# A change to a kernel

A Trainium2 kernel in raw Bass. Each change is traced through the code before it is run; then its result is given, and at the end why.

## The inputs

From the reference program:

~~~python
D_MODEL = 1024
BATCH = 1
SEQ = 1024
DEPTH = 1
DEC_BATCH = 8
DEC_SEQ = 1
PAST_LEN = 8192
PAGE_SIZE = 128
D_POOL = D_MODEL // 2
D_MLSTM = D_MODEL - D_POOL
POOL_WINDOWS = (2, 4, 8, 16)
POOL_GROUPS = len(POOL_WINDOWS)
POOL_GC = D_POOL // POOL_GROUPS
POOL_BUF = max(POOL_WINDOWS) - 1
NH = 4
DH = D_MLSTM // NH
MLSTM_CHUNK = 64
D_FF = 4 * D_MODEL
IN_DIM = D_POOL + 4 * D_MLSTM + 2 * NH
ALPHA = (2.0 * DEPTH) ** 0.25
BETA = (8.0 * DEPTH) ** -0.25
LN_EPS = 1e-5
kernel_name = "hymba_pool_mlstm_deepnorm_step"
_drawn_inputs = setup_inputs
def setup_inputs(seed: int = 0) -> dict:
    key = jax.random.key(seed)
    ks = jax.random.split(key, 24)
    nrm = jax.random.normal
    f32 = jnp.float32
    x_prompt = nrm(ks[0], (BATCH, SEQ, D_MODEL), f32)
    x_sample = nrm(ks[1], (DEC_BATCH, DEC_SEQ, D_MODEL), f32)
    state_pool = nrm(ks[2], (DEPTH, DEC_BATCH, POOL_BUF, D_POOL), f32)
    state_C = 0.5 * nrm(ks[3], (DEPTH, DEC_BATCH, NH, DH, DH), f32)
    state_n = 0.5 * nrm(ks[4], (DEPTH, DEC_BATCH, NH, DH), f32)
    state_m = nrm(ks[5], (DEPTH, DEC_BATCH, NH), f32)
    w_in = nrm(ks[6], (DEPTH, D_MODEL, IN_DIM), f32) * D_MODEL ** -0.5
    i_bias = 0.1 * nrm(ks[7], (DEPTH, NH), f32)
    f_bias = jnp.broadcast_to(jnp.linspace(3.0, 6.0, NH, dtype=f32), (DEPTH, NH)) + 0.1 * nrm(ks[8], (DEPTH, NH), f32)
    b_gate = jnp.concatenate([i_bias, f_bias], axis=-1)
    w_pool = nrm(ks[9], (DEPTH, POOL_GROUPS, POOL_GC, POOL_GC), f32) * POOL_GC ** -0.5
    pool_scale = 1.0 + 0.02 * nrm(ks[10], (DEPTH, D_POOL), f32)
    w_out = nrm(ks[11], (DEPTH, D_MODEL, D_MODEL), f32) * (D_MODEL ** -0.5) * BETA
    ln1_g = 1.0 + 0.02 * nrm(ks[12], (DEPTH, D_MODEL), f32)
    ln1_b = 0.02 * nrm(ks[13], (DEPTH, D_MODEL), f32)
    w_ff1 = nrm(ks[14], (DEPTH, D_MODEL, D_FF), f32) * D_MODEL ** -0.5
    b_ff1 = 0.02 * nrm(ks[15], (DEPTH, D_FF), f32)
    w_ff2 = nrm(ks[16], (DEPTH, D_FF, D_MODEL), f32) * (D_FF ** -0.5) * BETA
    b_ff2 = 0.02 * nrm(ks[17], (DEPTH, D_MODEL), f32)
    ln2_g = 1.0 + 0.02 * nrm(ks[18], (DEPTH, D_MODEL), f32)
    ln2_b = 0.02 * nrm(ks[19], (DEPTH, D_MODEL), f32)
    return {"x_prompt": x_prompt, "x_sample": x_sample,
            "state_pool": state_pool, "state_C": state_C, "state_n": state_n, "state_m": state_m,
            "w_in": w_in, "b_gate": b_gate, "w_pool": w_pool, "pool_scale": pool_scale,
            "w_out": w_out, "ln1_g": ln1_g, "ln1_b": ln1_b, "w_ff1": w_ff1, "b_ff1": b_ff1,
            "w_ff2": w_ff2, "b_ff2": b_ff2, "ln2_g": ln2_g, "ln2_b": ln2_b}
def setup_inputs(seed=0):
    import zlib
    import numpy as np
    out = dict(_drawn_inputs(seed))
    spreads = {}
    factors = {'pool_scale': 21.752,
     'ln1_g': 2.777,
     'b_ff1': 4.704,
     'b_ff2': 18.593,
     'ln2_g': 8.333,
     'ln2_b': 8.223,
     'ln1_b': 6.832}
    for name, (base, spread) in spreads.items():
        noise = np.random.default_rng([zlib.crc32(name.encode()), seed]).standard_normal(out[name].shape)
        drawn = base * np.exp(spread * noise) if base else spread * noise
        out[name] = jnp.asarray(drawn.astype(out[name].dtype))
    for name, factor in factors.items():
        out[name] = (out[name] * factor).astype(out[name].dtype)
    return out
~~~

## The kernel

This version passes the check below. Parts that the changes do not touch are left out, as marked.

~~~python
from contextlib import ExitStack
import concourse.bass as bass
from concourse import mybir
F32, F32R = mybir.dt.float32, mybir.dt.float32r
ACT = mybir.ActivationFunctionType
ALU = mybir.AluOpType
AX = mybir.AxisListType
P = 128
SEQ, NS = 1024, 8
D = 1024
KC = D // P
NT = SEQ + NS
# ... lines 13 to 19 left out
FG = 512
NG = DFF // FG
HALF = NT // 2
# ... lines 23 to 31 left out
TAIL_A, TAIL_B = 4 * P, 6 * P + NS
L2T = [(P * t, P) for t in range(5)] + [(6 * P, NS), (5 * P, P), (TAIL_B, P), (TAIL_B + P, P)]
XT = [(P * t, P) for t in range(SEQ // P)] + [(SEQ, NS)]
# ... lines 35 to 41 left out
N_PROJ = N_GATE + 6 * len(PROJ)
N_OUT = N_PROJ + NBLK * KC
GATE_ROWS = 100
PAIRS = NCH // 2
def build_layer(nc, a):
    ctx = ExitStack()
    with ctx:
# ... lines 49 to 65 left out
        Y = at("y_acc", [P, KC, NT], o_r1)
# ... lines 67 to 83 left out
        HL = at("h_lo", [P, FG // P, NT], o_xl, F32R)
        HH = at("h_hi", [P, FG // P, NT], o_xh, F32R)
# ... lines 86 to 89 left out
        DR = [at(f"d_raw{x}", [P, 4, 512], o_raw + 8192 * x) for x in range(9)]
        DL = [at(f"d_lo{x}", [P, 4, 512], o_raw + 8192 * x, F32R) for x in range(9)]
# ... lines 92 to 128 left out
        LNT = at("ln_stats", [P, 3, 20], o_end)
        IDN = put("identity", [P, P])
# ... lines 131 to 169 left out
        OUT = [at(f"out{x}", [P, D], o_raw + 6 * 8192 + 4096 * x) for x in range(3)]
        GB = at("ln2_gb", [P, 2, D], o_raw + 6 * 8192 + 12288)
        UN = at("u_nat", [P, 4 * P], R["state_qC"] + 32)
        NN = at("n_nat", [P, P], R["u_nat"])
        two = [ctx.enter_context(nc.psum_tensor(f"bank{i}", [P, 2, 512], F32)) for i in range(4)]
        bank = [two[i // 2][:, i % 2, :] for i in range(8)]
        PA, PC, PD = [two[2], two[0]], two[3], two[1]
        B_, S_, T_, D_, N_ = bank[3:8]
        def sem(name):
            return ctx.enter_context(nc.semaphore(name))
# ... lines 180 to 232 left out
        l2_pool, l2_last = sem("l2_pool"), sem("l2_last")
        gb_in, l2_T, l2_stats, l2_numbers, l2_sqrt, l2_norm, l2_g, l2_b = (
            sem("gb_in"), sem("l2_T"), sem("l2_stats"), sem("l2_numbers"), sem("l2_sqrt"), sem("l2_norm"), sem("l2_g"), sem("l2_b"))
        out_done = [sem(f"out_done{i}") for i in range(3)]
# ... lines 237 to 241 left out
        def halves(ap):
            return ap.rearrange("p (i n) -> p i n", i=2)
# ... lines 244 to 315 left out
        def quarter(u, x):
# ... lines 317 to 327 left out
        def blk(b):
            return slice(BLK * b, BLK * (b + 1))
# ... lines 330 to 333 left out
        hs_v = nc.dram_tensor("h_first", (FG // P, P, NT), F32, kind="Internal").ap().rearrange("c p n -> p c n")
        ops_v = nc.dram_tensor("h_ops", (NOP, NSU, P, HALF), F32, kind="Internal").ap().rearrange("x u p n -> x p u n")
        w2q_v = w2_v[:, 4:32, :].rearrange("p (u e) n -> p u e n", e=2)
        W2R, W2L, W2H = [DR[0], DR[5]], [DL[0], DL[5]], [DL[1], DL[3]]
        G1, B1, B2, PS, BF = 0, 8, 16, 24, 28
        n0T = CST[:, 60:92].rearrange("p (b h) -> p h b", h=NH)
        pr, sa = slice(0, SEQ), slice(SEQ, NT)
# ... lines 341 to 352 left out
        def token_dma(eng, tile, dram_p, dram_s, t, to_sbuf, s, tiles=TILES):
            t0, n = tiles[t]
            np_ = min(n, SEQ - t0)
            parts = [(tile[0:np_, :], dram_p[0, t0:t0 + np_, :])]
# ... lines 357 to 363 left out
        def load_x(eng, t):
            t0, n = XT[t]
            eng.dma_start(XNAT[0:n, t, :], a["x_prompt"][0, t0:t0 + n, :] if t0 < SEQ else a["x_sample"][:, 0, :]).then_inc(x_in[t], 16)
# ... lines 367 to 372 left out
        def pair(p):
            h, j = p // PAIRS, p % PAIRS
            return h, j, slice(2 * P * j, 2 * P * (j + 1))
        def gap_pair(u, i):
            gap = 6 * (u - 3) + i
            return (gap % 3, gap // 3) if gap >= 0 else (None, None)
        UCH = {(9, 0): 3, (9, 1): 2, (10, 0): 1, (10, 1): 0}
        ROW_PAD, ROW_INV, ROW_M, ROW_NEGM, ROW_Z, ROW_A, ROW_W, ROW_RX = 1, 2, 6, 7, 8, 9, 10, 11
        NPAIR = NH * PAIRS
        L2_BANK = (6, 0, 6, 0, 6, 4, 0, 2, 6)
        L2_READY = (1, 2, 3, 4, 5, 6, 8, 9, 11)
# ... lines 384 to 389 stand in the diff
            return bank[3 + (m + 1) % 3][:, 0:(TAIL_A, TAIL_B - TAIL_A)[m // 8]]
        @block.sync
        def _(sp):
            for t in range(3):
                load_x(sp, t)
            with nc.allow_non_contiguous_dma(reason="eight gate columns"):
                sp.dma_start(wslot(RAW, 0)[:, :, 0:2 * NH], w_in_v[:, :, 2560:2568]).then_inc(raw_in[0], 16)
            for t in range(3, len(XT)):
                load_x(sp, t)
            def load_rows(d):
                h, t0 = d // 2, 4 * P * (d % 2)
# ... lines 401 to 406 left out
                for g in range(2):
                    sp.dma_start(BR[:, d % 2, g, :], rows_d[g, h:h + 1, t0:t0 + 4 * P].to_broadcast([P, 4 * P])).then_inc(bc_in[d % 2], 16)
# ... lines 409 to 497 left out
            def load_w(g, x, dst):
                p0, n = GROUPS[g]
                cols = slice(512 * (x in (A21, A22)), 512 * (x in (A21, A22)) + 512)
# ... lines 501 to 540 left out
            for t in range(1, NOP * len(GROUPS)):
# ... lines 542 to 562 left out
                    sp.dma_start(W2R[1][:, :, :], w2_v[:, 0:4, 512:1024]).then_inc(w2_in[1], 16)
                elif i in (5, 6) and not more:
                    cs = slice(HALF * (i - 5), HALF * (i - 4))
                    if i == 5:
                        sp.wait_ge(hc_out[0], 32)
                        sp.wait_ge(hc_out[1], 16)
                    sp.dma_start(HR[:, :, cs], hs_v[:, :, cs]).then_inc(h_in[i - 5], 16)
# ... lines 570 to 579 stand in the diff
            G.memset(IDN[:, :], 0.0).then_inc(pool_step, 1)
            pool.wait_ge(pool_step, 1)
            G.affine_select(out=IDN[:, :], in_=IDN[:, :], compare_op=ALU.not_equal, fill=1.0, base=0,
                            pattern=[[-1, P]], channel_multiplier=1).then_inc(consts, 1)
            G.memset(ONES[:, :], 1.0).then_inc(consts, 1)
            G.memset(VA[:, :, DH:DH + 1], 1.0).then_inc(consts, 1)
            r = 0
# ... lines 587 to 597 left out
            G.memset(RC[:, :], 0.0).then_inc(consts, 1)
            G.memset(TN[0:NH, :], 1.0).then_inc(pool_step, 1)
            pool.wait_ge(pool_step, 2)
            G.memset(TN[0:NH, pr].rearrange("h (c t) -> h c t", t=P)[:, :, 0:1], 0.0).then_inc(consts, 1)
            pool.dma_start(a["pool_s"][0, :, 0:NBUF - 1, :], a["state_pool"][0, :, 1:NBUF, :]).then_inc(outs, 16)
            def keep(h, js):
                for j in js:
                    pool.wait_ge(gemm_read, N_GATE + 12 * h + (4, 6, 10)[j])
                    G.tensor_copy(in_rows(SM[:, j, :, :])[:, h, :] if j == 1 else SM[:, j, h, :],
                                  QKV[h % 2][:, j, sa]).then_inc(smp_kept, 1)
            def mask(p):
                pool.wait_ge(E_ready, 2 * (p + 1))
                G.affine_select(out=E[:, :, :], in_=E[:, :, :], compare_op=ALU.is_ge, fill=0.0, base=0,
# ... lines 611 to 688 left out
            for i, name in enumerate(("ln2_g", "ln2_b")):
                pool.dma_start(GB[:, i, :], a[name][0:1, :].to_broadcast([P, D])).then_inc(gb_in, 16)
            pool.wait_ge(gb_in, 32)
            for t, (t0, n) in enumerate(L2T[:8]):
                if t < N_NORMED:
                    pool.wait_ge(l2_norm, 2 * t + 2)
                    G.tensor_tensor(OUT[t % 3][0:n, :], OUT[t % 3][0:n, :], GB[0:n, 0, :], ALU.mult).then_inc(l2_pool, 1)
                    pool.wait_ge(l2_pool, t + 1)
# ... lines 697 to 702 stand in the diff
        @block.scalar
        def _(act):
            A = nc.scalar.activation
            def split_hi(u):
                act.wait_ge(raw_in[u % 2], RAW_AT[u])
                if u >= 2:
# ... lines 709 to 719 left out
            for s in range(2 * len(XT)):
                t0, n = XT[s // 2]
                act.wait_ge(xT_ready, s + 1)
                A(XH[:, 4 * (s % 2):4 * (s % 2) + 4, t0:t0 + n],
                  bank[3 + s % 4][:, :].rearrange("p (k n) -> p k n", k=4)[:, :, 0:n], ACT.Copy).then_inc(x_hi, 1)
# ... lines 725 to 730 left out
            def gate_low(b):
                act.wait_ge(gemm_done, b + 1)
                A(GL[0:NH + 1, 0, blk(b)], bank[b][64:64 + NH + 1, 0:BLK], ACT.Copy)
                A(GL[0:NH, 1, blk(b)], bank[b][96:96 + NH, 0:BLK], ACT.Copy).then_inc(x_hi, 1)
# ... lines 735 to 745 left out
            def evac(u, i):
# ... lines 747 to 750 left out
                src = bank[n % 3][:, 0:BLK]
                if kind == "U":
                    A(Y[:, UCH[u, f], blk(b)], src, ACT.Copy).then_inc(gemm_read, 1)
# ... lines 754 to 759 left out
                else:
                    A(Y[:, 4 + j, blk(b)], src, ACT.Sigmoid).then_inc(gemm_read, 1)
# ... lines 762 to 812 left out
            def seven(u):
# ... lines 814 to 819 left out
                def part(i):
# ... lines 821 to 840 left out
                A(by_k(place(WH, u, 3)), quarter(u, 2), ACT.Copy).then_inc(ps_hi, 1)
                act.wait_ge(gemm_done, n0 + 1)
                copy(0, 2, bank[3])
                A(by_k(place(WH, u, 1)), quarter(u, 3), ACT.Copy).then_inc(ps_hi, 1)
# ... lines 845 to 884 left out
            def cat_hi_part(b, heads):
# ... lines 886 to 896 left out
                A(XH[:, ks, blk(b)], Y[:, ks, blk(b)], ACT.Copy).then_inc(cat_hi, 1)
            for u in range(1, U_OUT):
# ... lines 899 to 905 left out
                for i in range(3 if u == 1 else 0, 6):
# ... lines 907 to 918 left out
                    part, p = gap_pair(u, i)
# ... lines 920 to 928 left out
            for i, g in enumerate((3, 2, 1, 0)):
                for b in range(NBLK):
                    act.wait_ge(mixed, 3 * i + b + 1)
                    A(Y[:, g, blk(b)], bank[b][:, 0:BLK], ACT.Copy, scale=CST[:, PS + g:PS + g + 1]).then_inc(mixed_read, 1)
# ... lines 933 to 952 left out
            def square(b, m0, m1):
# ... lines 954 to 959 left out
                A(SQ[:, m0:m1, :], Y[:, m0:m1, blk(b)], ACT.Square).then_inc(squared, 1)
# ... lines 961 to 965 left out
            def x1_half(b, h):
# ... lines 967 to 972 left out
                A(XH[:, ks, blk(b)], Y[:, ks, blk(b)], ACT.Copy).then_inc(x1_hi, 1)
# ... lines 974 to 991 left out
            def hidden(i):
# ... lines 993 to 996 left out
                A(hc(b)[:, c, :], bank[n % 3][:, 0:BLK], ACT.Relu, bias=CST[:, BF + c:BF + c + 1]).then_inc(gemm_read, 1)
# ... lines 998 to 1005 left out
            def up_unit(j, r, first=False, last=False):
# ... lines 1007 to 1010 left out
                A(halves(TMP[:, 0, :]), pair_sum(PA[r]), ACT.Copy).then_inc(up_copied, 1)
# ... lines 1012 to 1021 left out
                A(halves(TMP[:, 1, :]), pair_sum(PA[r]), ACT.Copy).then_inc(up_copied, 1)
# ... lines 1023 to 1027 left out
                A(halves(TMP[:, 0, :]), pair_sum(PD), ACT.Copy).then_inc(up_copied, 1)
# ... lines 1029 to 1046 left out
                A(halves(HT[:, 1, 0:HALF]), pair_sum(PA[r]), ACT.Relu, bias=SMALL[:, 5 + 2 * r:6 + 2 * r]).then_inc(up_copied, 1)
# ... lines 1048 to 1067 left out
            def z_copy(t, m):
                if (t, m) in copy_no:
                    act.wait_ge(dn_done, 4 * t + m + 1)
                    A(halves(Z[:, Z_OF[t % NOP], m, :]), pair_sum(PM[m]), ACT.Copy).then_inc(z_copied, 1)
# ... lines 1072 to 1092 left out
            up_unit(0, 0, first=True)
# ... lines 1094 to 1100 left out
            for t in range(NOP * len(GROUPS)):
# ... lines 1102 to 1117 left out
                if t == NOP * len(GROUPS) - 4:
                    act.wait_ge(w2_in[0], 16)
                    A(W2H[0][:, :, :], W2R[0][:, :, :], ACT.Copy).then_inc(w2_hi, 1)
                elif t == NOP * len(GROUPS) - 2:
                    act.wait_ge(w2_in[1], 16)
                    A(W2H[1][:, :, :], W2R[1][:, :, :], ACT.Copy).then_inc(w2_hi, 1)
            for x in range(2):
                cs = slice(HALF * x, HALF * (x + 1))
                act.wait_ge(h_in[x], 16)
                A(HH[:, :, cs], HR[:, :, cs], ACT.Copy).then_inc(h_hi, 1)
            def l2_root(t):
                n, q = L2T[t][1], t % 3
                act.wait_ge(l2_stats, 2 * t + 2)
                A(LNT[0:n, q, 15:16], LNT[0:n, q, 13:14], ACT.Sqrt, bias=EPSC[0:n, :]).then_inc(l2_sqrt, 1)
            def l2_normed(t):
                n, q = L2T[t][1], t % 3
                act.wait_ge(l2_numbers, 2 * t + 2)
                if t >= 3:
                    act.wait_ge(out_done[t % 3], 16 * (t // 3))
# ... lines 1137 to 1149 stand in the diff
                for o in range(4 * half, 4 * half + 4):
                    ins = A(Y[:, o, tail_cols(2)], Y[:, o, tail_cols(2)], ACT.Identity, bias=CST[:, B2 + o:B2 + o + 1])
                ins.then_inc(y_biased, 1)
            add_bias(0)
            add_bias(1)
            for t in range(N_NORMED):
                l2_root(t)
                l2_normed(t)
            for t in range(N_NORMED, 8):
# ... lines 1159 to 1169 stand in the diff
            stt = V.scalar_tensor_tensor
            def split_lo(u):
                dve.wait_ge(hi_done, u + 1)
                if u == 0:
                    raw, hi, lo = wslot(RAW, 0), gslot(WH).bitcast(F32), gslot(WH)
                    V.tensor_tensor(lo[:, :, 64:64 + NH], raw[:, :, 0:NH], hi[:, :, 0:NH], ALU.subtract)
                    V.tensor_tensor(lo[:, :, 96:96 + NH], raw[:, :, NH:2 * NH], hi[:, :, 32:32 + NH],
# ... lines 1177 to 1194 left out
            for s in range(2 * len(XT)):
                t0, n = XT[s // 2]
                ks = slice(4 * (s % 2), 4 * (s % 2) + 4)
                dve.wait_ge(x_hi, s + 1)
                V.tensor_tensor(XL[:, ks, t0:t0 + n],
                                bank[3 + s % 4][:, :].rearrange("p (k n) -> p k n", k=4)[:, :, 0:n],
                                XH[:, ks, t0:t0 + n].bitcast(F32), ALU.subtract).then_inc(x_lo, 1)
                if s == 5:
                    split_lo(0)
            def first_unit_lo(f):
                dve.wait_ge((x_hi, hi_done)[f], (2 * len(XT) + 1, 2)[f])
                cs = slice(P * f, P * (f + 1))
                V.tensor_tensor(wslot(WL, 1)[:, :, cs], wslot(RAW, 1)[:, :, cs], wslot(WH, 1)[:, :, cs].bitcast(F32),
                                ALU.subtract).then_inc((x_lo, lo_done)[f], 1)
            def gate_rows(b):
                dve.wait_ge(x_hi, 2 * len(XT) + 2 + b)
                stt(TF[0:NH, blk(b)], bank[b][32:32 + NH, 0:BLK], SMALL[0:NH, 1:2], GL[0:NH, 1, blk(b)], ALU.add, ALU.add)
                stt(TI[0:NH, blk(b)], bank[b][0:NH, 0:BLK], SMALL[0:NH, 0:1], GL[0:NH, 0, blk(b)], ALU.add, ALU.add)\
# ... lines 1213 to 1222 left out
            row(stt(TF[0:NH, :], TF[0:NH, :], 0.0, TZ[0:NH, :], ALU.min, ALU.subtract))
# ... lines 1224 to 1226 left out
            V.tensor_tensor_scan(TBS[0:NH, pr], TN[0:NH, pr], TF[0:NH, pr], 0.0, ALU.mult, ALU.add)
# ... lines 1228 to 1232 left out
            V.tensor_copy(SMALL[0:NH, 40:49], TM[0:NH, SEQ - 1:NT])
# ... lines 1234 to 1251 left out
            for i, (g, src) in enumerate(((1, last_of_chunk), (1, of_samples), (2, of_samples), (3, of_samples))):
                onehot = IDN[:, 32 * g:32 * g + NH].rearrange("p (h o) -> p h o", o=1).to_broadcast([P, NH, NS])
                ins = V.tensor_tensor(ST[:, i, :, :], src.to_broadcast([P, NH, NS]), onehot, ALU.mult)
# ... lines 1255 to 1263 left out
            def gate_h(p):
                h, j, cs = pair(p)
                dve.wait_ge(s_ready, p + 2)
                V.tensor_tensor(Y[:, 4 + h, cs], S_[:, 256:512], Y[:, 4 + h, cs], ALU.mult).then_inc(y_ready, 1)
            def att1(p):
                h, j, cs = pair(p)
# ... lines 1270 to 1274 left out
                V.tensor_tensor(QI[:, :, :].rearrange("p i n -> p (i n)"), QKV[h % 2][:, 0, cs], row_slice(p, 1),
                                ALU.mult).then_inc(qi_ready, 1)
                dve.wait_ge(v_ready, p + 1)
                V.tensor_tensor(KW[:, :, :], T_[:, 0:256].rearrange("p (i n) -> p i n", i=2),
                                COLS[:, 2 * j:2 * j + 2, 2, h:h + 1].to_broadcast([P, 2, P]), ALU.mult).then_inc(kw_ready, 1)
                dve.wait_ge(s_ready, p + 1)
                dve.wait_ge(Em_ready, p + 1)
                V.tensor_tensor(PT[:, :, :].rearrange("p i n -> p (i n)"), S_[:, 0:256],
                                E[:, :, :].rearrange("p i n -> p (i n)"), ALU.mult).then_inc(P_ready, 1)
                if p:
                    gate_h(p - 1)
            def att2(p):
                h, j, _ = pair(p)
                dve.wait_ge(dC_ready, p + 1)
                for i in range(2):
# ... lines 1290 to 1293 left out
                    else:
# ... lines 1295 to 1297 left out
                        stt(new, old, BC[:, 0, h, c:c + 1], d, ALU.mult, ALU.add).then_inc(C_ready, 1)
            def att3(p):
# ... lines 1300 to 1304 left out
                stt(SMALL[:, 34:36], den, -1.0, SMALL[:, 32:34], ALU.mult, ALU.max).then_inc(den_ready, 1)
# ... lines 1306 to 1331 left out
            def window_last(g):
# ... lines 1333 to 1338 left out
                stt(u[:, sa], ST[:, 9, 0, :], 1.0 / w, u[:, sa], ALU.mult, ALU.subtract).then_inc(pooled, 1)
# ... lines 1340 to 1412 left out
            def ps_lo_raw(u, c, x, hi):
                dve.wait_ge(ps_hi, at_su(u)(5, c))
                lo = wslot(RL, u)[:, 4 * (x % 2):4 * (x % 2) + 4, P * (x // 2):P * (x // 2 + 1)]
                V.tensor_tensor(lo, quarter(u, x), by_k(place(WH, u, hi)).bitcast(F32), ALU.subtract).then_inc(ps_lo, 1)
            def ps_add(u, c, f, b, product, copied, src):
# ... lines 1418 to 1424 left out
                stt(y, src[:, 0:BLK], DH ** -0.5 if kind == "A" and f else 1.0, y, ALU.mult, ALU.add).then_inc(ps_added, 1)
# ... lines 1426 to 1452 left out
            def w_out_rows(u, i):
                if u in (4, 5) and i in (2, 5):
# ... lines 1455 to 1458 left out
                    if (u, i) == (5, 5):
                        dve.wait_ge(wr_sum, KC)
                        V.tensor_scalar(WM[:, :], WM[:, :], -1.0 / D, None, ALU.mult).then_inc(wr_sum, 1)
# ... lines 1462 to 1504 left out
            for u in range(1, U_OUT):
# ... lines 1506 to 1518 left out
                if u == 9:
# ... lines 1520 to 1522 left out
                    V.tensor_tensor(ST[:, 1, :, :], n0T, in_rows(ST[:, 2, :, :]), ALU.mult).then_inc(prod_ready, 1)
                    V.tensor_tensor(in_rows(ST[:, 8, :, :]), v_s, dw_s, ALU.mult).then_inc(smp_n, 1)
# ... lines 1525 to 1527 left out
                def att_part(i):
                    part, p = gap_pair(u, i)
# ... lines 1530 to 1559 left out
            def sample_rows():
# ... lines 1561 to 1563 left out
                V.tensor_tensor(Y[:, 4:8, sa], Y[:, 4:8, sa], num, ALU.mult).then_inc(smp_y, 1)
# ... lines 1565 to 1568 left out
            def new_C(x):
# ... lines 1570 to 1576 left out
                stt(planes, planes, IW[:, 0:1], PROD[:, :, :], ALU.mult, ALU.add).then_inc(C_new, 1)
            split_lo(U_OUT + 1)
            def variance(x0, x1, t, stats):
                L = LNT[0:x0.shape[0], t % 3, :]
                V.bn_stats(L[:, 0:6], x0)
                V.bn_stats(L[:, 6:12], x1).then_inc(stats, 1)
                dve.wait_ge(stats, 2 * t + 1)
                V.bn_aggr(L[:, 12:14], L[:, 0:12]).then_inc(stats, 1)
            def scale_and_shift(t, sqrt_done, numbers, tiles):
# ... lines 1586 to 1589 left out
                V.tensor_scalar(L[:, 17:18], L[:, 12:13], L[:, 16:17], -1.0, ALU.mult, ALU.mult).then_inc(numbers, 1)
# ... lines 1591 to 1606 left out
            def normed(b, h):
                dve.wait_ge(ln_rstd, RSTD0 + b + 1)
                r = Y[:, 4 * h:4 * h + 4, blk(b)]
                V.tensor_tensor(r, r, over_blocks(RSTD[:, :], 4), ALU.mult).then_inc(ln_norm, 1)
# ... lines 1611 to 1714 left out
            def up_unit(j, r, first=False, last=False):
# ... lines 1716 to 1721 left out
                V.tensor_tensor(halves(HT[:, 0, 0:HALF]), halves(TMP[:, 0, :]), pair_sum(PC), ALU.add).then_inc(up_added, 1)
# ... lines 1723 to 1731 left out
                V.tensor_tensor(halves(HT[:, 1, HALF:NT]), halves(TMP[:, 0, :]), pair_sum(PA[r]), ALU.add).then_inc(up_added, 1)
# ... lines 1733 to 1740 left out
                V.tensor_tensor(halves(HT[:, 0, HALF:NT]), halves(TMP[:, 1, :]), pair_sum(PD), ALU.add).then_inc(up_added, 1)
# ... lines 1742 to 1804 left out
            def d_add(t, m):
# ... lines 1806 to 1819 left out
                if g == 0:
                    stt(y, y, ALPHA, pair_sum(PM[m]), ALU.mult, ALU.add).then_inc(dn_added, 1)
# ... lines 1822 to 1827 left out
            def combine_t1():
# ... lines 1829 to 1831 left out
                stt(y22, y22, ALPHA, Z[:, 1, :, :], ALU.mult, ALU.add).then_inc(combined, 1)
# ... lines 1833 to 1852 left out
            def w2_lo_part(p):
                dve.wait_ge(w2_hi, p + 1)
                V.tensor_tensor(W2L[p][:, :, :], W2R[p][:, :, :], W2H[p][:, :, :].bitcast(F32), ALU.subtract).then_inc(w2_lo, 1)
            def last_h_lo(x):
                cs = slice(HALF * x, HALF * (x + 1))
                dve.wait_ge(h_hi, x + 1)
                V.tensor_tensor(HL[:, :, cs], HR[:, :, cs], HH[:, :, cs].bitcast(F32), ALU.subtract).then_inc(h_lo, 1)
            def add_down(m):
# ... lines 1861 to 1868 left out
                stt(y, z, CST[:, B2 + o:B2 + o + 1], y, ALU.add, ALU.add).then_inc(down_read, 1)
            def ln2_variance(t):
                n = L2T[t][1]
                dve.wait_ge(l2_T, L2_READY[t])
                if t >= 3:
                    dve.wait_ge(l2_norm, 2 * (t - 2))
                variance(bank[L2_BANK[t]][0:n, :], bank[L2_BANK[t] + 1][0:n, :], t, l2_stats)
            def ln2_first_half(t):
                n = L2T[t][1]
                dve.wait_ge(l2_T, L2_HALF[t])
                dve.wait_ge(l2_norm, 2 * (t - 2))
                V.bn_stats(LNT[0:n, t % 3, 0:6], bank[L2_BANK[t]][0:n, :])
            def ln2_second_half(t):
                n = L2T[t][1]
                L = LNT[0:n, t % 3, :]
                dve.wait_ge(l2_T, L2_READY[t])
                V.bn_stats(L[:, 6:12], bank[L2_BANK[t] + 1][0:n, :]).then_inc(l2_stats, 1)
                dve.wait_ge(l2_stats, 2 * t + 1)
                V.bn_aggr(L[:, 12:14], L[:, 0:12]).then_inc(l2_stats, 1)
            def ln2_tile(t):
                return two[L2_BANK[t] // 2][0:L2T[t][1], :, :]
            def gb_rows(x, n):
                return GB[0:n, x, :].rearrange("p (i n) -> p i n", i=2)
            def ln2_centred_gain(t):
                n, x = L2T[t][1], ln2_tile(t)
                dve.wait_ge(l2_stats, 2 * t + 2)
                stt(x, x, LNT[0:n, t % 3, 12:13], gb_rows(0, n), ALU.subtract, ALU.mult).then_inc(l2_g, 1)
            def ln2_scale(t):
                L = LNT[0:L2T[t][1], t % 3, :]
                dve.wait_ge(l2_sqrt, t + 1)
                V.reciprocal(L[:, 16:17], L[:, 15:16]).then_inc(l2_numbers, 1)
            def early_ln2(m):
                if m in LN2_EARLY:
                    t = LN2_EARLY[m]
                    ln2_variance(t)
                    if t < N_NORMED:
                        scale_and_shift(t, l2_sqrt, l2_numbers, L2T)
                    else:
                        add_down(15)
                        dve.wait_ge(gb_in, 32)
                        ln2_centred_gain(t)
                        ln2_scale(t)
            x11, x12, x21, x22 = (Y[:, 4 * (x // 2):4 * (x // 2) + 4, HALF * (x % 2):HALF * (x % 2 + 1)] for x in range(4))
# ... lines 1912 to 1930 left out
            up_unit(0, 0, first=True)
# ... lines 1932 to 1987 left out
                elif m == 6:
                    combine_t3(2, m)
                if m < 15:
                    add_down(m)
                early_ln2(m)
            for t in (4, 5, 6):
# ... lines 1994 to 2011 stand in the diff
                return nc.tensor.matmul(out, lhsT, rhs, start=start, stop=stop, skip_group_check=True)
            def tr(out, in_):
                n = in_.shape[0]
                return nc.tensor.transpose(out, in_, IDN[0:n, 0:n])
            def split_product(out, w_hi, w_lo, x_hi_, x_lo_, ks, before=None):
                for i, k in enumerate(ks):
                    if before:
                        before(k)
                    mm(out, w_hi(k), x_hi_(k), i == 0, False)
                    mm(out, w_hi(k), x_lo_(k), False, False)
                    last = mm(out, w_lo(k), x_hi_(k), False, i == len(ks) - 1)
                return last
            def x_tiles(t0, t1):
                for s in range(2 * t0, 2 * t1):
                    t, half = s // 2, s % 2
                    n = XT[t][1]
                    if half == 0:
# ... lines 2029 to 2031 left out
                    for k in range(4):
                        last = tr(bank[3 + s % 4][:, P * k:P * k + n],
                                  XNAT[0:n, t, P * (4 * half + k):P * (4 * half + k + 1)])
                    last.then_inc(xT_ready, 1)
            def gates(b, ks=range(KC)):
                pe.wait_ge(x_lo, 6 * b + 6)
                for k in ks:
                    mm(bank[b][0:GATE_ROWS, 0:BLK], gslot(WH)[:, k, :], XH[:, k, blk(b)], k == 0, False)
                    last = mm(bank[b][0:GATE_ROWS, 0:BLK], gslot(WH)[:, k, :], XL[:, k, blk(b)], False, k == KC - 1)
# ... lines 2041 to 2043 left out
            def keep_busy(n):
                for _ in range(n):
                    mm(N_[:, 0:P], IDN[:, :], IDN[:, :])
# ... lines 2047 to 2066 left out
            def unit_product(u, f, b, n, ks=range(KC), before=None):
                pe.wait_ge(gemm_read, n - 2)
                cs = slice(P * f, P * (f + 1))
                return split_product(bank[n % 3][:, 0:BLK], lambda k: wslot(WH, u)[:, k, cs], lambda k: wslot(WL, u)[:, k, cs],
                                     lambda k: XH[:, k, blk(b)], lambda k: XL[:, k, blk(b)], ks, before)
            def att1(p):
# ... lines 2073 to 2083 left out
                h, j, cs = pair(p)
                kT, qT, vT = QKV[h % 2][:, 1, :], QKV[h % 2][:, 0, :], QKV[h % 2][:, 2, :]
                for i in range(2):
                    c = slice(P * (2 * j + i), P * (2 * j + i + 1))
                    last = mm(S_[:, P * i:P * (i + 1)], kT[:, c], qT[:, c])
                last.then_inc(s_ready, 1)
                for x, src in enumerate((kT, vT)):
                    for i in range(2):
                        c = slice(P * (2 * j + i), P * (2 * j + i + 1))
                        last = tr(T_[:, 256 * x + P * i:256 * x + P * (i + 1)], src[:, c])
                last.then_inc(kvT_ready, 1)
            def att2(p):
# ... lines 2096 to 2098 left out
                for i in range(2):
                    last = mm(D_[:, 129 * i:129 * (i + 1)], KW[:, i, :], VA[:, i, :])
# ... lines 2101 to 2118 left out
            def seven(u):
                n, n0 = at_su(u), N_GATE + 6 * (u - 1)
                first = u == SU0
# ... lines 2122 to 2133 left out
                def part(i):
# ... lines 2135 to 2175 left out
            for u in range(1, U_OUT):
# ... lines 2177 to 2186 left out
                for i in range(6):
# ... lines 2188 to 2200 left out
                    if u == 2 and i == 1:
# ... lines 2202 to 2207 left out
                        mm(N_[:, 0:P], ONES[:, :], ST[:, 0:4, :, :].rearrange("p a h b -> p (a h b)")).then_inc(colT, 1)
                    part, p = gap_pair(u, i)
# ... lines 2210 to 2217 left out
            for i, g in enumerate((3, 2, 1, 0)):
                pe.wait_ge(pooled, i + 1)
                for b in range(NBLK):
# ... lines 2221 to 2224 left out
                    mm(bank[b][:, 0:BLK], WP[:, g, :], Y[:, g, blk(b)]).then_inc(mixed, 1)
                if i == 0:
                    att1(NPAIR)
            def half_product(u, f, ks):
                n, cs = N_PROJ + f, slice(P * f, P * (f + 1))
# ... lines 2230 to 2240 left out
            def square_sums(b):
# ... lines 2242 to 2246 left out
                mm(D_[:, 0:BLK], ONES[:, :], SSQ[:, :]).then_inc(var_ready, 1)
            for p in range(2 * len(OUT_ORDER)):
# ... lines 2249 to 2274 left out
                elif p == 6:
                    pe.wait_ge(qC_ready, 4)
                    mm(N_[:, 264:296], RP[:, :], ROWSEL[:, :, :].rearrange("p b h -> p (b h)")).then_inc(kvs_T, 1)
# ... lines 2278 to 2281 left out
            def classical(i):
                b, s, f = i // 4, U_FFN + i % 4 // 2, i % 2
                n, cs = N_OUT + i, slice(P * f, P * (f + 1))
# ... lines 2285 to 2291 left out
            def product(out, w_hi, w_lo, x_hi_, x_lo_, start, stop):
                for i in range(2):
                    o, ns = out[:, i, 0:HB], slice(HB * i, HB * (i + 1))
                    for k in range(4):
                        mm(o, w_hi(k), x_hi_[:, k, ns], start and k == 0, False)
                        mm(o, w_hi(k), x_lo_[:, k, ns], False, False)
                        last = mm(o, w_lo(k), x_hi_[:, k, ns], False, stop and k == 3)
# ... lines 2299 to 2302 left out
            def up_unit(j, r, first=False):
# ... lines 2304 to 2308 left out
                if not first:
                    pe.wait_ge(up_copied, n(4, -4))
                product(PA[r], hi(0), raw_lo(0), *X11, True, False)
                if not (first and r == 0):
# ... lines 2313 to 2316 left out
                if first and r == 0:
                    pe.wait_ge(t_lo, 1)
                product(PA[r], hi(2), sum_lo(0), *XT2, False, False)
                if first and r == 0:
# ... lines 2321 to 2327 left out
                if first and r == 0:
# ... lines 2329 to 2336 left out
            def down_op(t):
# ... lines 2338 to 2341 left out
                for m in range(4):
                    cs = slice(P * m, P * (m + 1))
# ... lines 2344 to 2352 left out
                    for x in range(2):
                        o, ns = PM[m][:, x, 0:HB], slice(HB * x, HB * (x + 1))
                        for k in range(nk):
                            mm(o, w_hi[:, k, cs], h_hi_[:, k, ns], k == 0, False)
                            mm(o, w_hi[:, k, cs], h_lo_[:, k, ns], False, False)
                            last = mm(o, w_lo[:, k, cs], h_hi_[:, k, ns], False, k == nk - 1)
                    last.then_inc(dn_done, 1)
            def down_step(after):
                for m in range(16):
                    b, p, o = m // 8, m % 8 // 4, m % 4
                    cs = slice(P * o, P * (o + 1))
# ... lines 2364 to 2372 left out
                    split_product(tail_bank(m), lambda k: W2H[p][:, k, cs], lambda k: W2L[p][:, k, cs],
                                  lambda k: HH[:, k, tail_cols(b)], lambda k: HL[:, k, tail_cols(b)], range(FG // P)).then_inc(down_done, 1)
                    after(m)
            def sum_T(t):
                t0, n = L2T[t]
                pe.wait_ge(down_read, 3 + KC * (1 + (t0 >= TAIL_A)))
                if 2 <= t < 5:
                    pe.wait_ge(l2_norm, 2 * (t - 1))
                elif t == 6:
                    pe.wait_ge(l2_norm, 8)
                for f in range(KC):
                    last = tr(bank[L2_BANK[t] + f // 4][0:n, P * (f % 4):P * (f % 4 + 1)], Y[:, f, t0:t0 + n])
                last.then_inc(l2_T, 1)
            def y_T(t):
                t0, n = L2T[t]
                pe.wait_ge(y_biased, 2)
                if t < 8:
                    pe.wait_ge(down_read, 18)
# ... lines 2391 to 2398 stand in the diff
                for k in range(FG // P):
# ... lines 2400 to 2405 stand in the diff
                    sum_T(LN2_EARLY[m])
            for i in range(12):
                classical(i)
                if i == 0:
                    square_sums(2)
            up_unit(0, 0, first=True)
            up_unit(0, 1, first=True)
            with pe.Fori(1, NSU // 2) as j:
# ... lines 2414 to 2416 left out
                down_op(t)
            down_step(early_ln2)
            y_T(7)
            sum_T(4)
            sum_T(5)
            token_product(7, 0)
            sum_T(6)
# ... lines 2424 to 2430 stand in the diff
def kernel(**inputs):
    import numpy as _np
    import concourse.bacc as _bacc
    from concourse import mybir as _mybir
    from concourse.bass_utils import run_bass_kernel_spmd as _run
    nc = _bacc.Bacc("TRN2", target_bir_lowering=False, num_devices=1)
    arrays, args = {}, {}
# ... lines 2438 to 2446 left out
~~~

## The check

Each version is built for the chip and then run in the instruction-level simulator with its race detector on. The run must end, and the outputs must be finite and agree with the reference within bounds. A version can fail by a data race, a semaphore race, a deadlock, NaN or inf, wrong values, a read of memory that it has not written, or a refusal by the build. The simulator fills memory that was never written with NaN and refuses most reads of bytes that still belong to an earlier tile.

## Change 1, to the kernel above

~~~diff
--- before.py
+++ after.py
@@ -384,6 +384,7 @@
         L2_HALF = {7: 7, 8: 10}
         LN2_EARLY = {8: 0, 10: 1, 12: 2, 14: 3}
         N_NORMED = 3
+        LAST_HALF = two[2][:, :, 0:256]
         def tail_cols(b):
             return (slice(0, TAIL_A), slice(TAIL_A, TAIL_B), slice(TAIL_B, NT))[b]
         def tail_bank(m):
@@ -570,10 +571,11 @@
             for t in range(len(L2T) - 1):
                 sp.wait_ge(l2_b, t + 1)
                 token_dma(sp, OUT[t % 3][0:L2T[t][1], :], a["y_prompt"], a["y_sample"], t, False, out_done[t % 3], L2T)
-            sp.wait_ge(l2_last, 2)
-            sp.dma_start(a["y_sample"][:, 0, :], OUT[2][SEQ - L2T[8][0]:L2T[8][1], :]).then_inc(out_done[2], 16)
+            t0 = L2T[8][0]
+            sp.wait_ge(l2_b, 10)
+            sp.dma_start(a["y_prompt"][0, t0:SEQ, 0:512], OUT[2][0:SEQ - t0, 0:512]).then_inc(out_done[2], 16)
             for s in range(3):
-                sp.wait_ge(out_done[s], 48 + 32 * (s == 2))
+                sp.wait_ge(out_done[s], 48 + 48 * (s == 2))
         @block.gpsimd
         def _(pool):
             G = nc.gpsimd
@@ -697,6 +699,11 @@
                 else:
                     pool.wait_ge(l2_norm, 2 * t + 2)
                 G.tensor_tensor(OUT[t % 3][0:n, :], OUT[t % 3][0:n, :], GB[0:n, 1, :], ALU.add).then_inc(l2_b, 1)
+            n = L2T[8][1]
+            for q in range(2):
+                cs = slice(256 * q, 256 * (q + 1))
+                pool.wait_ge(l2_norm, 2 * 8 + q + 1)
+                G.tensor_tensor(OUT[2][0:n, cs], OUT[2][0:n, cs], GB[0:n, 1, cs], ALU.add).then_inc(l2_b, 1)
             pool.wait_ge(outs, 16 * 3)
             pool.wait_ge(c_out, 16 * NH)
             pool.wait_ge(state_out, 16 * NH)
@@ -1137,13 +1144,14 @@
                 for half in range(2):
                     A(OUT[t % 3][0:n, 512 * half:512 * (half + 1)], bank[L2_BANK[t] + half][0:n, :], ACT.Identity,
                       bias=LNT[0:n, q, 17:18], scale=LNT[0:n, q, 16:17]).then_inc(l2_norm, 1)
-            def l2_scaled(t):
+            def l2_scaled(t, w=512):
                 n, q = L2T[t][1], t % 3
                 act.wait_ge(l2_g, t - N_NORMED + 1)
                 act.wait_ge(l2_numbers, 2 * N_NORMED + t - N_NORMED + 1)
                 act.wait_ge(out_done[t % 3], 16 * (t // 3))
-                for half in range(2):
-                    A(OUT[t % 3][0:n, 512 * half:512 * (half + 1)], bank[L2_BANK[t] + half][0:n, :], ACT.Copy,
+                for part in range(2):
+                    cs = slice(w * part, w * (part + 1))
+                    A(OUT[t % 3][0:n, cs], bank[L2_BANK[t] + part][0:n, :] if w == 512 else bank[L2_BANK[t]][0:n, cs], ACT.Copy,
                       scale=LNT[0:n, q, 16:17]).then_inc(l2_norm, 1)
             def add_bias(half):
                 act.wait_ge(combined, (5, 8)[half])
@@ -1159,11 +1167,14 @@
                 l2_root(t)
                 l2_scaled(t)
             l2_root(8)
-            t0 = L2T[8][0]
-            for half in range(2):
-                cs = slice(512 * half, 512 * (half + 1))
-                act.wait_ge(l2_last, half + 1)
+            l2_scaled(8, 256)
+            t0, n = L2T[8]
+            for q in (2, 3):
+                cs = slice(256 * q, 256 * (q + 1))
+                act.wait_ge(l2_last, q - 1)
                 act.dma_start(a["y_prompt"][0, t0:SEQ, cs], OUT[2][0:SEQ - t0, cs]).then_inc(out_done[2], 16)
+            act.wait_ge(l2_b, 10)
+            act.dma_start(a["y_sample"][:, 0, :], OUT[2][SEQ - t0:n, :]).then_inc(out_done[2], 16)
         @block.vector
         def _(dve):
             V = nc.vector
@@ -1994,18 +2005,32 @@
                 ln2_variance(t)
                 ln2_centred_gain(t)
                 ln2_scale(t)
-            for t in (7, 8):
-                ln2_first_half(t)
-                ln2_second_half(t)
-                ln2_centred_gain(t)
-                ln2_scale(t)
+            ln2_first_half(7)
+            ln2_second_half(7)
+            ln2_centred_gain(7)
+            ln2_scale(7)
             n = L2T[8][1]
-            dve.wait_ge(l2_g, 9 - N_NORMED)
+            x, z = bank[L2_BANK[8]][0:n, :], LAST_HALF[0:n, :, :]
+            quarters = LNT[0:n, :, :].rearrange("p q c -> p (q c)")
+            dve.wait_ge(l2_norm, 2 * 7)
+            dve.wait_ge(l2_stats, 2 * 8)
+            for q in range(4):
+                dve.wait_ge(l2_T, (10, 10, 11, 12)[q])
+                last = V.bn_stats(quarters[:, 6 * q:6 * q + 6], x[:, 256 * q:256 * (q + 1)] if q < 2 else LAST_HALF[0:n, q - 2, :])
+            last.then_inc(l2_stats, 1)
+            dve.wait_ge(l2_stats, 2 * 8 + 1)
+            V.bn_aggr(LNT[0:n, 2, 12:14], quarters[:, 0:24]).then_inc(l2_stats, 1)
+            dve.wait_ge(l2_stats, 2 * 8 + 2)
+            stt(x, x, LNT[0:n, 2, 12:13], GB[0:n, 0, 0:512], ALU.subtract, ALU.mult).then_inc(l2_g, 1)
+            ln2_scale(8)
+            stt(z, z, LNT[0:n, 2, 12:13], halves(GB[0:n, 0, 512:1024]), ALU.subtract, ALU.mult).then_inc(l2_g, 1)
+            dve.wait_ge(l2_g, 10 - N_NORMED)
             dve.wait_ge(l2_numbers, 2 * N_NORMED + 9 - N_NORMED)
             dve.wait_ge(out_done[2], 32)
-            for half in range(2):
-                stt(OUT[2][0:n, 512 * half:512 * (half + 1)], bank[L2_BANK[8] + half][0:n, :], LNT[0:n, 2, 16:17],
-                    GB[0:n, 1, 512 * half:512 * (half + 1)], ALU.mult, ALU.add).then_inc(l2_last, 1)
+            for q in (2, 3):
+                cs = slice(256 * q, 256 * (q + 1))
+                stt(OUT[2][0:n, cs], z[:, q - 2, :], LNT[0:n, 2, 16:17],
+                    GB[0:n, 1, cs], ALU.mult, ALU.add).then_inc(l2_last, 1)
         @block.tensor
         def _(pe):
             def mm(out, lhsT, rhs, start=True, stop=True):
@@ -2391,8 +2416,12 @@
                 else:
                     pe.wait_ge(l2_norm, 10)
                 for f in range(KC):
-                    nc.tensor.matmul(bank[L2_BANK[t] + f // 4][0:n, P * (f % 4):P * (f % 4 + 1)], Y[:, f, t0:t0 + n], IDN[:, :],
-                                     start=f % 4 == 0, stop=False, is_transpose=True, skip_group_check=True)
+                    o, first = bank[L2_BANK[t] + f // 4][0:n, P * (f % 4):P * (f % 4 + 1)], f % 4 == 0
+                    if t == 8 and f >= 4:
+                        if f == 4:
+                            pe.wait_ge(l2_norm, 12)
+                        o, first = LAST_HALF[0:n, f // 2 - 2, P * (f % 2):P * (f % 2 + 1)], f % 2 == 0
+                    nc.tensor.matmul(o, Y[:, f, t0:t0 + n], IDN[:, :], start=first, stop=False, is_transpose=True, skip_group_check=True)
             def token_product(t, half):
                 ts = slice(L2T[t][0], L2T[t][0] + L2T[t][1])
                 o = bank[L2_BANK[t] + half][0:L2T[t][1], :]
@@ -2400,6 +2429,15 @@
                     mm(o, HH[:, k, ts], W2H[half][:, k, :], False, False)
                     mm(o, HH[:, k, ts], W2L[half][:, k, :], False, False)
                     last = mm(o, HL[:, k, ts], W2H[half][:, k, :], False, k == FG // P - 1)
+                last.then_inc(l2_T, 1)
+            def token_quarter(t, quarter):
+                ts = slice(L2T[t][0], L2T[t][0] + L2T[t][1])
+                half, cs = quarter // 2, slice(256 * (quarter % 2), 256 * (quarter % 2 + 1))
+                o = LAST_HALF[0:L2T[t][1], quarter % 2, :]
+                for k in range(FG // P):
+                    mm(o, HH[:, k, ts], W2H[half][:, k, cs], False, False)
+                    mm(o, HH[:, k, ts], W2L[half][:, k, cs], False, False)
+                    last = mm(o, HL[:, k, ts], W2H[half][:, k, cs], False, k == FG // P - 1)
                 last.then_inc(l2_T, 1)
             def early_ln2(m):
                 if m in LN2_EARLY:
@@ -2424,7 +2462,8 @@
             token_product(7, 1)
             y_T(8)
             token_product(8, 0)
-            token_product(8, 1)
+            for quarter in (2, 3):
+                token_quarter(8, quarter)
 _OUTS = [("y_prompt", (1, 1024, 1024)), ("y_sample", (8, 1, 1024)), ("pool_p", (1, 1, 15, 512)),
          ("C_p", (1, 1, 4, 128, 128)), ("n_p", (1, 1, 4, 128)), ("m_p", (1, 1, 4)), ("pool_s", (1, 8, 15, 512)),
          ("C_s", (1, 8, 4, 128, 128)), ("n_s", (1, 8, 4, 128)), ("m_s", (1, 8, 4))]
~~~

### Trace

1. Hunks in order.
 - New view `LAST_HALF = two[2][:, :, 0:256]`: banks 4 and 5, first 256 columns of each.
 - Sync: the last store becomes `y_prompt` columns 0:512 after `l2_b` 10; the final wait on `out_done[2]` goes from 80 to 96.
 - Pool: two 256-column bias adds on `OUT[2]`, incrementing `l2_b`.
 - Scalar: `l2_scaled` gains `w`; tile 8 runs with 256; then two quarter stores and the `y_sample` store.
 - Vector: tile 8 gets four `bn_stats` in `LNT` columns 0:24, two gain steps and two final quarters.
 - Tensor: `y_T(8)` sends f = 4..7 to `LAST_HALF`; `token_quarter` replaces `token_product(8, 1)`.

2. Geometry. `L2T[8]` is (904, 128), so `SEQ - t0` is 120 and rows 120:128 are the samples. `L2_BANK[8]` is 6. Banks 4 and 5 belonged to tile 5, (768, 8). Bank 7 is now unused by tile 8.

3. Does `y_T(8)` overwrite banks 4 and 5 too soon? It first waits `l2_norm` 10, which frees bank 6 from tile 4. At f = 4 it waits `l2_norm` 12. Scalar adds two per tile, so 12 means that both reads of tile 5 are complete, and Scalar read them after Vector's in-place gain through `l2_g`. The earlier `tail_bank` use is behind `sum_T(5)`, which waited `down_read` 3 + 8·2 = 19. Tile 5's reads close the question.

4. Do the accumulation flags survive? Here f = 4 gives slot 0, columns 0:128, start true; f = 5 gives columns 128:256, start false; f = 6 starts bank 5; f = 7 follows. Each bank is cleared once, before anything there is to be kept. The Trainium skill's PSUM page says that `first_mm` clears bits over the whole bank on the written quadrants, and that an fp32 transpose sets bits. `token_quarter` passes start false, so it adds. Quarter 2 has `half` = 1, `cs` 0:256, `o` in bank 4, model columns 512:768; quarter 3 has 256:512 in bank 5. The columns match those of f = 4,5 and f = 6,7.

5. Count `l2_T`. Tiles 0..3 give 1..4, `sum_T(4)` 5, `sum_T(5)` 6, `token_product(7, 0)` 7, `sum_T(6)` 8, `token_product(7, 1)` 9, `token_product(8, 0)` 10, and the quarters 11 and 12. Vector waits (10, 10, 11, 12), matching banks 6, 6, 4, 5. While Tensor writes bank 5, Vector reads 6 or 4, so no bank is shared.

6. Do the four statistics overwrite live `LNT` numbers? The slot pitch is 20. Flat columns 0:20 are slot 0 (tile 6), and 20:24 are slot 1 columns 0:4 (tile 7's `bn_stats`). Of slot 0's mean, variance, root and reciprocal at 12..16, the last read is Scalar's scale of tile 6, which reads the reciprocal at 16. `dve.wait_ge(l2_norm, 2 * 7)` waits for 14, the second half of tile 6. Tile 7's statistics are read by its `bn_aggr`, which brings `l2_stats` to 16, and `dve.wait_ge(l2_stats, 2 * 8)` holds for that. Tile 7's live columns 12, 13, 15, 16 of slot 1 are flat 32..36, outside the writes. Slot 2 starts at flat 40. No live number is touched.

7. `last` increments `l2_stats` to 17, the wait is for 17, `bn_aggr` makes 18, and both Scalar's root (2·8+2) and Vector wait 18. The three earlier `bn_stats` precede `last` on Vector's queue, which the Trainium skill's PSUM page calls strict FIFO. Are they covered by the last one's increment alone? The old `variance` depended on one increment after two `bn_stats` in the same manner, and the engine page holds the next op until the pipe empties. The last one has its own wait. Equal chunks of 256 aggregate to the mean and variance of 1024.

8. Gain and scale. `stt(x, ...)` works in place on bank 6 with `GB` 0:512, `l2_g` 6. `ln2_scale(8)` waits `l2_sqrt` 9, then increments `l2_numbers` to 6 + 6 = 12. `stt(z, ...)` covers [128, 2, 256] against `halves(GB[..., 512:1024])`, also [128, 2, 256], `l2_g` 7. Each has one PSUM input and one SBUF tensor, all starting at partition 0. Scalar waits `l2_g` 8−3+1 = 6 and numbers 6+5+1 = 12, then reads bank 6 while Vector is on 4 and 5: no bank conflict. Vector waits `l2_g` 10−3 = 7 before reading `z` again.

9. Output columns. Scalar writes `OUT[2]` 0:256 and 256:512 with `l2_norm` 17 and 18; Pool waits 16+q+1 = 17, 18 and raises `l2_b` from 8 to 9 and 10. Vector writes 512:768 and 768:1024 with the bias already added, `l2_last` 1 and 2. Columns are disjoint. Both writers first wait `out_done[2]` at 32, the stores of tiles 2 and 5, so the buffer is free.

10. Stores. Sync reads 0:512 after `l2_b` 10. Scalar waits `l2_last` `q - 1` = 1, 2 for its quarters. The sample store takes all 1024 columns: `l2_b` 10 covers the left half and the earlier `l2_last` 2 wait on the same queue covers the right half. DRAM ranges are disjoint, and together they fill rows 904:1024 and all eight samples.

11. Can a wait at 32 on `out_done[2]` be met by a tile 8 store? Sync's store follows Pool, which follows Scalar's own wait at 32; Scalar's quarter stores follow Vector's wait at 32. So the first two stores have fully landed before any tile 8 increment. The final total is 2 + 1 + 2 + 1 = 6 stores, 96 = 48 + 48. The count agrees.

12. Does a cycle appear? Tensor at `l2_norm` 12 needs Scalar's tile 5, which needs Vector's tile 5 (`l2_T` 6, already issued) and the store of tile 2. Vector at `l2_norm` 14 needs Scalar's tile 6, whose gain and numbers Vector issued earlier, and tile 3's store (`out_done[0]` 32), which Pool and Sync reach without tile 8. Nothing waits back on tile 8.

13. Forecast: no fault was found on any engine. The riskiest access is `bn_stats` over slots 0 and 1 of `LNT`, closed by `dve.wait_ge(l2_norm, 2 * 7)` with `dve.wait_ge(l2_stats, 2 * 8)`; next is reuse of banks 4 and 5, closed by `pe.wait_ge(l2_norm, 12)`. The version is expected to pass.

Verdict before the run: it passes the check (chance of passing: 88 in 100).

### Result

The version passed the check.

## Why change 1 passed

A near version failed with a data race:

~~~text
PsumBankConflict: PSUM bank conflict (core 0): DVE READ(bank3) and the earlier PE WRITE(bank3) both use PSUM bank 7, partitions 0-31, and nothing orders them: the earlier instruction is PE instruction #7653 and engine DVE is only synchronized with PE instructions through #7641.
Prior Instruction I-10829 :  PE Matmult out=[dt.float32@bank3_set+768:[[1024, 128], [1, 256]]] in=[dt.float32r@d_lo3_90_set+1792:[[2048, 128], [1, 256]], dt.float32r@h_lo_72_set+4000:[[4128, 128], [1, 128]]] start_tensor_calc=False stop_tensor_calc=True tile_size=(128, 128) tile_position=(0, 0)  update:S[l2_T]++1
[cut]
~~~

From that version to this one (the hunks that bear on the fault; 2 others are left out):

~~~diff
--- before.py
+++ after.py
@@ -385,4 +385,5 @@
         LN2_EARLY = {8: 0, 10: 1, 12: 2, 14: 3}
         N_NORMED = 3
+        LAST_HALF = two[2][:, :, 0:256]
         def tail_cols(b):
             return (slice(0, TAIL_A), slice(TAIL_A, TAIL_B), slice(TAIL_B, NT))[b]
@@ -2015,12 +2017,12 @@
             for q in range(4):
                 dve.wait_ge(l2_T, (10, 10, 11, 12)[q])
-                last = V.bn_stats(quarters[:, 6 * q:6 * q + 6], x[:, q // 2, 256 * (q % 2):256 * (q % 2 + 1)])
+                last = V.bn_stats(quarters[:, 6 * q:6 * q + 6], x[:, 256 * q:256 * (q + 1)] if q < 2 else LAST_HALF[0:n, q - 2, :])
             last.then_inc(l2_stats, 1)
             dve.wait_ge(l2_stats, 2 * 8 + 1)
             V.bn_aggr(LNT[0:n, 2, 12:14], quarters[:, 0:24]).then_inc(l2_stats, 1)
             dve.wait_ge(l2_stats, 2 * 8 + 2)
-            stt(x[:, 0, :], x[:, 0, :], LNT[0:n, 2, 12:13], GB[0:n, 0, 0:512], ALU.subtract, ALU.mult).then_inc(l2_g, 1)
+            stt(x, x, LNT[0:n, 2, 12:13], GB[0:n, 0, 0:512], ALU.subtract, ALU.mult).then_inc(l2_g, 1)
             ln2_scale(8)
-            stt(x[:, 1, :], x[:, 1, :], LNT[0:n, 2, 12:13], GB[0:n, 0, 512:1024], ALU.subtract, ALU.mult).then_inc(l2_g, 1)
+            stt(z, z, LNT[0:n, 2, 12:13], halves(GB[0:n, 0, 512:1024]), ALU.subtract, ALU.mult).then_inc(l2_g, 1)
             dve.wait_ge(l2_g, 10 - N_NORMED)
             dve.wait_ge(l2_numbers, 2 * N_NORMED + 9 - N_NORMED)
@@ -2415,6 +2417,10 @@
                     pe.wait_ge(l2_norm, 10)
                 for f in range(KC):
-                    nc.tensor.matmul(bank[L2_BANK[t] + f // 4][0:n, P * (f % 4):P * (f % 4 + 1)], Y[:, f, t0:t0 + n], IDN[:, :],
-                                     start=f % 4 == 0, stop=False, is_transpose=True, skip_group_check=True)
+                    o, first = bank[L2_BANK[t] + f // 4][0:n, P * (f % 4):P * (f % 4 + 1)], f % 4 == 0
+                    if t == 8 and f >= 4:
+                        if f == 4:
+                            pe.wait_ge(l2_norm, 12)
+                        o, first = LAST_HALF[0:n, f // 2 - 2, P * (f % 2):P * (f % 2 + 1)], f % 2 == 0
+                    nc.tensor.matmul(o, Y[:, f, t0:t0 + n], IDN[:, :], start=first, stop=False, is_transpose=True, skip_group_check=True)
             def token_product(t, half):
                 ts = slice(L2T[t][0], L2T[t][0] + L2T[t][1])
@@ -2428,5 +2434,5 @@
                 ts = slice(L2T[t][0], L2T[t][0] + L2T[t][1])
                 half, cs = quarter // 2, slice(256 * (quarter % 2), 256 * (quarter % 2 + 1))
-                o = bank[L2_BANK[t] + half][0:L2T[t][1], cs]
+                o = LAST_HALF[0:L2T[t][1], quarter % 2, :]
                 for k in range(FG // P):
                     mm(o, HH[:, k, ts], W2H[half][:, k, cs], False, False)
~~~

The tightest place is the overlap of Tensor's last product with Vector's statistics. Vector reads quarter 2 once `l2_T` reaches 11, while Tensor is already writing quarter 3. PSUM accesses by two engines must be ordered by bank and quadrant, not by address: the PSUM skill page says so, and the message enforces it. The line that keeps this right is `o = LAST_HALF[0:L2T[t][1], quarter % 2, :]`, with `LAST_HALF = two[2][:, :, 0:256]`: quarter 2 lies in bank 4 and quarter 3 in bank 5.

The near version used `bank[L2_BANK[t] + half][0:L2T[t][1], cs]`, so both quarters lay in bank 7. Its message names a PE write at `bank3_set+768`, which is bank 7 from column 256, quarter 3. Vector was synchronised through #7641. A quarter has 4 x 3 = 12 matmuls, and 7653 - 12 = 7641, so #7641 ends quarter 2. The reader is likely the `bn_stats` released by `l2_T` 11.

Moving the data also needed free banks: `pe.wait_ge(l2_norm, 12)` holds Tensor until Scalar has read tile 5 out of banks 4 and 5. `first = f % 2 == 0` starts each bank once before the products accumulate.

The trace in hindsight. The forecast was right. Step 5 decided it: "While Tensor writes bank 5, Vector reads 6 or 4" is exactly the separation that the near version lacked, and steps 3 and 4 closed the reuse and accumulation flags of banks 4 and 5. The recount agrees: `l2_T` 12, `l2_norm` 14 and 18, `l2_stats` 16 to 18, `l2_g` 7, `l2_numbers` 12, `out_done[2]` 96. Step 13 ranked the `LNT` overwrite as riskiest; the near run shows the bank split mattered at least as much. For step 7's pipe emptying, the Vector skill page warns that DRAIN is not a data-visibility fence, so that part is weak support; the simulator accepted the single increment, and the chip is not run.

To carry over. When one PSUM product is cut into pieces so that Vector can read one while Tensor writes the next, check that the pieces lie in different banks, and that the borrowed banks' last reader is waited for and each bank starts its own accumulation.
